# A change to a kernel

A Trainium2 kernel in Tile. Each change is traced through the code before it is run; then its result is given, and at the end why.

## The inputs

From the reference program:

~~~python
D_MODEL = 2048
BATCH = 1
SEQ = 256
DEPTH = 1
DEC_BATCH = 8
DEC_SEQ = 1
PAST_LEN = 2048
PAGE_SIZE = 128
N_MLSTM_HEADS = 4
MLSTM_DK = D_MODEL // 8
MLSTM_DV = D_MODEL // 4
MLSTM_QK = N_MLSTM_HEADS * MLSTM_DK
MLSTM_V = N_MLSTM_HEADS * MLSTM_DV
MLSTM_CHUNK = 64
HEAD_DIM = 64
N_Q_HEADS = D_MODEL // HEAD_DIM
N_KV_HEADS = 4
GROUP = N_Q_HEADS // N_KV_HEADS
ATT_Q = N_Q_HEADS * HEAD_DIM
ATT_KV = N_KV_HEADS * HEAD_DIM
WINDOW = 128
ROT_DIM = HEAD_DIM // 4
ROPE_THETA = 500000.0
D_FF = 11 * D_MODEL // 4
CONV_WIDTH = 3
EPS = 1e-6
D_IN = 2 * MLSTM_QK + 2 * MLSTM_V + 2 * N_MLSTM_HEADS + ATT_Q + 2 * ATT_KV + 2 * D_MODEL
kernel_name = "hybrid_mlstm_swa_sink_convffn_step"
_drawn_inputs = setup_inputs
def setup_inputs(seed: int = 0) -> dict:
    key = jax.random.key(seed)
    ks = jax.random.split(key, 24)
    f32 = jnp.float32
    L = DEPTH
    def nrm(k, shape, s):
        return jax.random.normal(k, shape, f32) * s
    return {
        "x_prompt": nrm(ks[0], (BATCH, SEQ, D_MODEL), 1.0),
        "x_sample": nrm(ks[1], (DEC_BATCH, DEC_SEQ, D_MODEL), 1.0),
        "state_mlstm_c": nrm(ks[2], (L, DEC_BATCH, N_MLSTM_HEADS, MLSTM_DV, MLSTM_DK), 0.1),
        "state_mlstm_n": nrm(ks[3], (L, DEC_BATCH, N_MLSTM_HEADS, MLSTM_DK), 0.1),
        "state_mlstm_m": nrm(ks[4], (L, DEC_BATCH, N_MLSTM_HEADS), 0.5),
        "cache_swa_k": nrm(ks[5], (L, DEC_BATCH, WINDOW, N_KV_HEADS, HEAD_DIM), 1.0),
        "cache_swa_v": nrm(ks[6], (L, DEC_BATCH, WINDOW, N_KV_HEADS, HEAD_DIM), 1.0),
        "state_ffn_conv": nrm(ks[7], (L, DEC_BATCH, CONV_WIDTH - 1, 2 * D_FF), 1.0),
        "g_pre_mix": 1.0 + nrm(ks[8], (L, D_MODEL), 0.05),
        "w_in": nrm(ks[9], (L, D_MODEL, D_IN), D_MODEL ** -0.5),
        "b_if": jnp.concatenate([-1.0 + nrm(ks[10], (L, N_MLSTM_HEADS), 0.1),
                                 3.0 + nrm(ks[11], (L, N_MLSTM_HEADS), 0.1)], axis=-1),
        "attn_sinks": nrm(ks[12], (L, N_Q_HEADS), 0.5),
        "w_branch_a": nrm(ks[13], (L, MLSTM_V, D_MODEL), MLSTM_V ** -0.5),
        "w_branch_b": nrm(ks[14], (L, ATT_Q, D_MODEL), ATT_Q ** -0.5),
        "w_out": nrm(ks[15], (L, D_MODEL, D_MODEL), D_MODEL ** -0.5),
        "g_post_mix": 1.0 + nrm(ks[16], (L, D_MODEL), 0.05),
        "g_pre_ffn": 1.0 + nrm(ks[17], (L, D_MODEL), 0.05),
        "w_up": nrm(ks[18], (L, D_MODEL, 2 * D_FF), D_MODEL ** -0.5),
        "w_conv": nrm(ks[19], (L, CONV_WIDTH, 2 * D_FF), CONV_WIDTH ** -0.5),
        "b_conv": nrm(ks[20], (L, 2 * D_FF), 0.02),
        "w_down": nrm(ks[21], (L, D_FF, D_MODEL), D_FF ** -0.5),
        "g_post_ffn": 1.0 + nrm(ks[22], (L, D_MODEL), 0.05),
    }
def setup_inputs(seed=0):
    import zlib
    import numpy as np
    out = dict(_drawn_inputs(seed))
    spreads = {}
    factors = {'attn_sinks': 4.85, 'b_conv': 3.44}
    for name, (base, spread) in spreads.items():
        noise = np.random.default_rng([zlib.crc32(name.encode()), seed]).standard_normal(out[name].shape)
        drawn = base * np.exp(spread * noise) if base else spread * noise
        out[name] = __import__('jax').numpy.asarray(drawn.astype(out[name].dtype))
    for name, factor in factors.items():
        out[name] = (out[name] * factor).astype(out[name].dtype)
    return out
~~~

## The kernel

This version passes the check below. Parts that the changes do not touch are left out, as marked.

~~~python
from contextlib import ExitStack
import numpy as np
import concourse.bacc as bacc
import concourse.bass as bass
import concourse.tile as tile
from concourse import mybir
from concourse.bass_utils import run_bass_kernel_spmd
F32 = mybir.dt.float32
F32R = mybir.dt.float32r
AF = mybir.ActivationFunctionType
ALU = mybir.AluOpType
AX = mybir.AxisListType
NOSYNC = mybir.DependencyInfo(mybir.DependencyClass.NoSync, mybir.DependencyReason.DATA)
PSUM = bass.MemoryType.PSUM
D = 2048
TP = 256
NB = 8
NT = TP + NB
KT = D // 128
DFF = 5632
FT = DFF // 128
EPS = 1e-6
PAST = 2048
NEG = -1.0e30
C_COS, C_SIN, C_MASK, C_UO, C_MGT, C_NEG3, C_SNK, C_SNKS, C_LEN = 0, 264, 528, 912, 1168, 1296, 1680, 1712, 1714
F_W, F_PAST, F_LEN = 0, 88 * 4, 88 * 4 + 88 * 16
def build(tc, a, o):
    nc = tc.nc
    V, S, G, T = nc.vector, nc.scalar, nc.gpsimd, nc.tensor
    with ExitStack() as ctx:
        wp = ctx.enter_context(tc.tile_pool(name="wp", bufs=3))
        up = ctx.enter_context(tc.tile_pool(name="up", bufs=28))
        cp = ctx.enter_context(tc.tile_pool(name="cp", bufs=6))
        kp = ctx.enter_context(tc.tile_pool(name="kp", bufs=1))
        tp = ctx.enter_context(tc.tile_pool(name="tp", bufs=2))
        pa = ctx.enter_context(tc.tile_pool(name="pa", bufs=4, space=PSUM))
        pm = ctx.enter_context(tc.tile_pool(name="pm", bufs=4, space=PSUM))
        dr = ctx.enter_context(tc.tile_pool(name="dr", bufs=1, space=bass.MemoryType.DRAM))
        def u(dt=F32, shape=(128, 4, NT), nm="u"):
            return up.tile(list(shape), dt, tag="u", name=nm)
        def cslot(shape, nm="cs"):
            return cp.tile(list(shape), F32, tag="c", name=nm)
        def bank(nm="m"):
            return pm.tile([128, 512], F32, tag="m", name=nm)
        def tmp(nm, shape=(128, NT), bufs=2, tag=None, dt=F32):
            return tp.tile(list(shape), dt, tag=tag or nm, name=nm, bufs=bufs)
        running, waiting = [], []
        clock = [0, 0]
        latest = [None, None]
        def paced(ins, engine):
            tc.add_manual_dep(ins.ins, latest[engine].ins.name, NOSYNC, reason="paced")
        def step():
            clock[0] += 1
            if waiting and clock[0] >= clock[1]:
                gen, gap = waiting.pop(0)
                clock[1] = clock[0] + gap
                running.append(gen)
            for gen in list(running):
                if next(gen, 1):
                    running.remove(gen)
        def launch(gen, gap=0):
            waiting.append((gen, gap))
        def drain():
            while running or waiting:
                clock[1] = 0
                step()
        def product(src, n, xh, xl, K, cuts=None, ahead=None):
            ps = [pa.tile([128, 512], F32, tag="a", name="acc") for _ in range(n)]
            if cuts is None:
                cuts = list(range(0, K, 8 // n)) + [K]
            for k0, k1 in zip(cuts, cuts[1:]):
                kn = k1 - k0
                if ahead:
                    ahead(k0, k1)
                with tc.high_priority(0 if ahead else 4000):
                    raw = wp.tile([128, 8, 128], F32, tag="raw", name="raw")
                    wh = wp.tile([128, 8, 128], F32R, tag="wh", name="wh")
                    wl = wp.tile([128, 8, 128], F32R, tag="wl", name="wl")
                    m = n * kn
                    nc.sync.dma_start(out=raw[:, :m, :].rearrange("p (n k) c -> p n k c", n=n),
                                      in_=src[:, :, k0:k0 + kn, :].rearrange("n p k c -> p n k c"))
                    latest[0] = S.copy(out=wh[:, :m, :], in_=raw[:, :m, :])
                    latest[1] = V.tensor_sub(out=wl[:, :m, :], in0=raw[:, :m, :], in1=wh[:, :m, :].bitcast(F32))
                for i in range(n):
                    for k in range(kn):
                        kt, w = k0 + k, i * kn + k
                        h, l = xh[kt // 4][:, kt % 4, :], xl[kt // 4][:, kt % 4, :]
                        T.matmul(ps[i][:, :NT], wh[:, w, :], h, start=kt == 0, stop=False)
                        T.matmul(ps[i][:, :NT], wh[:, w, :], l, start=False, stop=False)
                        T.matmul(ps[i][:, :NT], wl[:, w, :], h, start=False, stop=kt == K - 1)
                if kn == 8:
                    step()
            return [p[:, :NT] for p in ps]
        def one(src, j, xh, xl, K=KT):
            return product(src[j:j + 1], 1, xh, xl, K)[0]
        def split(hi, lo, src):
            S.copy(out=hi, in_=src)
            V.tensor_sub(out=lo, in0=src, in1=hi.bitcast(F32))
        xh, xl = [u(F32R, nm="xh") for _ in range(4)], [u(F32R, nm="xl") for _ in range(4)]
        xr = [u(nm="xr") for _ in range(4)]
        gv = kp.tile([128, 4, 16], F32, name="gv")
        WT = a["w_in"]
        T_QM, T_KM, T_VM, T_OM, T_QA, T_KA, T_GA, T_GB = 0, 8, 16, 32, 48, 64, 68, 84
        onec = kp.tile([128, 1], F32, name="onec")
        V.memset(onec, 1.0)
        epsc = kp.tile([128, 1], F32, name="epsc")
        V.memset(epsc, EPS)
        warm = tmp("warm", (128, NT), tag="t3", dt=F32R)
        V.memset(warm.bitcast(F32), 0.0)
        S.activation(out=tmp("w1", (128, 1)), in_=onec, func=AF.Sqrt)
        wb = bank("warm")
        for i in range(18):
            T.matmul(wb[:, :NT], warm[:, 0:128], warm, start=i == 0, stop=i == 17)
        def squares(ps, sq, k, n):
            for t, t0 in enumerate((0, 128, NT - 128)):
                T.matmul(ps[:, t:t + 1], sq[:, t0:t0 + 128], onec, start=k == 0 and t == 0, stop=k == n - 1 and t == 2,
                         skip_group_check=True)
        pend = []
        xacc = u(shape=(128, 2, NT), nm="xacc")
        def flush_squares():
            for k0, k1 in pend:
                xc = xr[k0 // 4][:, k0 % 4:k0 % 4 + k1 - k0, :]
                if k1 <= 2:
                    S.activation(out=xacc[:, k0:k1, :], in_=xc, func=AF.Square)
                else:
                    sq = u(shape=(128, 2, NT), nm="sq")
                    S.activation(out=sq, in_=xc, func=AF.Square)
                    V.tensor_add(out=xacc, in0=xacc, in1=sq)
            pend.clear()
        def load_x(k0, k1):
            nc.sync.dma_start(out=xr[k0 // 4][:, k0 % 4:k0 % 4 + k1 - k0, :], in_=a["x"][:, k0:k1, :])
            if k0 == 0:
                nc.sync.dma_start(out=gv, in_=a["g"])
            for k in range(k0, k1):
                xk, gk = xr[k // 4][:, k % 4, :], gv[:, 0, k:k + 1]
                hi, lo = xh[k // 4][:, k % 4, :], xl[k // 4][:, k % 4, :]
                S.activation(out=hi, in_=xk, func=AF.Copy, scale=gk)
                V.scalar_tensor_tensor(out=lo, in0=xk, scalar=gk, in1=hi.bitcast(F32),
                                       op0=ALU.mult, op1=ALU.subtract)
            flush_squares()
            pend.append((k0, k1))
        psk = product(WT[T_KA:T_KA + 4], 4, xh, xl, KT, [0, 1, 2, 4, 6, 8, 10, 12, 14, 16], load_x)
        flush_squares()
        kc = kp.tile([128, 256], F32, name="kc")
        ident, ones = kc[:, 0:128], kc[:, 128:256]
        kt_ = kp.tile([128, C_LEN], F32, tag="kbig", name="katt")
        bif = kp.tile([4, 2], F32, name="bif")
        ms = kp.tile([8, 4], F32, name="ms")
        d8 = kp.tile([8, 8], F32, name="d8")
# ... lines 150 to 156 left out
        UO = kt_[:, C_UO:C_UO + 256]
        snk, snks = kt_[:, C_SNK:C_SNK + 32], kt_[:, C_SNKS:C_SNKS + 1]
        kr_ = kp.tile([128, 768], F32R, tag="sA", name="kr_")
        Mgt_r, NEG_r, id_r, ones_r = kr_[:, 0:128], kr_[:, 128:512], kr_[:, 512:640], kr_[:, 640:768]
        V.tensor_copy(out=kr_[:, 0:512], in_=kt_[:, C_MGT:C_MGT + 512])
        V.tensor_copy(out=kr_[:, 512:768], in_=kc)
        def rstd_from(sqs, nm, ahead=5000):
            with tc.high_priority(ahead):
                ps = bank("rs")
                for i, sq in enumerate(sqs):
                    squares(ps, sq, i, len(sqs))
                q = tmp("rq", (128, 16), tag="rq")
                v, r, w = q[:, 0:3], q[:, 3:6], q[:, 6:9]
                S.activation(out=r, in_=ps[:, 0:3], func=AF.Sqrt, scale=1.0 / D, bias=epsc)
                V.tensor_scalar(out=v, in0=ps[:, 0:3], scalar1=1.0 / D, scalar2=EPS, op0=ALU.mult, op1=ALU.add)
                V.reciprocal(out=r, in_=r)
                V.tensor_mul(out=w, in0=r, in1=r)
                V.scalar_tensor_tensor(out=w, in0=w, scalar=-0.5, in1=v, op0=ALU.mult, op1=ALU.mult)
                V.scalar_tensor_tensor(out=r, in0=w, scalar=1.5, in1=r, op0=ALU.add, op1=ALU.mult)
                pb = bank("rb")[:, :NT]
                for t, (c0, c1, i0) in enumerate(((0, 128, 0), (128, 256, 0), (256, NT, 120))):
                    T.matmul(pb[:, c0:c1], r[:, t:t + 1].to_broadcast([128, 128]), ident[:, i0:i0 + c1 - c0],
                             start=True, stop=True)
                if not nm:
                    return pb
                sb = kp.tile([128, NT], F32, tag="rstd", name=nm)
                S.copy(out=sb, in_=pb)
                return sb
        def load_sqrt(src):
            S.activation(out=tmp("w1", (128, 1)), in_=src, func=AF.Sqrt)
        rstd = rstd_from([xacc[:, 0, :], xacc[:, 1, :]], "rstd")
        rot = list(range(8, 16)) + list(range(0, 8)) + list(range(16, 32))
        V.tensor_mul(out=cosT, in0=cosT, in1=rstd)
        V.tensor_mul(out=sinT, in0=sinT, in1=rstd)
        def rope(dst, src):
            kr, sh = tmp("kr", tag="t1"), tmp("sh", tag="t2")
            V.stream_shuffle(out=sh, in_=src, mask=rot)
            V.tensor_mul(out=kr, in0=src, in1=cosT)
            G.tensor_mul(out=sh, in0=sh, in1=sinT)
            G.tensor_add(out=dst, in0=kr, in1=sh)
        KZh, KZl = ([u(F32R, (128, 2, 2, 256), nm) for _ in range(2)] for nm in ("KZh", "KZl"))
        VHL = u(F32R, (128, 2, 4, 128), "VHL")
        kraw, kro = u(nm="kraw"), u(nm="kro")
        kvs = kp.tile([128, 4, NB], F32, name="kvs")
        for f in range(4):
            S.copy(out=kraw[:, f, :], in_=psk[f])
        for f in range(2):
            G.memset(KZh[f].bitcast(F32), 0.0)
            G.memset(KZl[f].bitcast(F32), 0.0)
        for f in range(2):
            rope(kro[:, f, :], kraw[:, f, :])
            for h in range(2):
                src = kro[64 * h:64 * h + 64, f, 0:TP]
                for par in range(2):
                    S.copy(out=KZh[f][64 * par:64 * par + 64, h, par, :], in_=src)
                for par in range(2):
                    V.tensor_sub(out=KZl[f][64 * par:64 * par + 64, h, par, :], in0=src,
                                 in1=KZh[f][64 * h:64 * h + 64, h, h, :].bitcast(F32))
        G.dma_start(out=o["k_new"], in_=kro[:, 0:2, 128:NT])
        for f in range(2):
            V.tensor_mul(out=kro[:, 2 + f, :], in0=kraw[:, 2 + f, :], in1=rstd)
            b = bank("vt")
            for t in range(2):
                T.transpose(b[:, 128 * t:128 * t + 128], kro[:, 2 + f, 128 * t:128 * t + 128], ident)
# ... lines 221 to 223 left out
        G.dma_start(out=o["v_new"], in_=kro[:, 2:4, 128:NT])
        V.tensor_copy(out=kvs, in_=kro[:, :, TP:NT])
# ... lines 226 to 384 left out
        ps = pa.tile([128, 512], F32, tag="a", name="acc")[:, :NT]
        for k0 in (0, 8):
            with tc.high_priority(4000):
                raw = wp.tile([128, 8, 128], F32, tag="raw", name="raw")
                wg = wp.tile([128, 8, 128], F32R, tag="wh", name="wh")
# ... lines 390 to 397 left out
        R_I, R_LF = gr[0:4, 0, :], gr[0:4, 1, :]
        t0, t1, t2, t3 = (gt[0:4, i, :] for i in range(4))
        rows = kp.tile([128, 4, 256], F32R, tag="sB", name="rows")
        G.memset(rows.bitcast(F32), 0.0)
        S.copy(out=t1, in_=ps[64:68, :])
        S.copy(out=t2, in_=ps[96:100, :])
        V.tensor_add(out=R_I, in0=ps[0:4, :], in1=t1)
        V.tensor_mul(out=R_I, in0=R_I, in1=rstd[0:4, :])
        V.tensor_scalar(out=R_I, in0=R_I, scalar1=bif[:, 0:1], scalar2=None, op0=ALU.add)
        V.tensor_add(out=t0, in0=ps[32:36, :], in1=t2)
        V.tensor_mul(out=t0, in0=t0, in1=rstd[0:4, :])
        gc = kp.tile([128, 4, 4], F32, name="gc")
        gch = kp.tile([128, 2, 4], F32R, name="gch")
        gcl = kp.tile([128, 2, 4], F32, name="gcl")
        sel = kp.tile([128, 4, 128], F32R, tag="sC", name="sel")
        for h in range(4):
            V.tensor_copy(out=sel[:, h, :], in_=ident[:, h:h + 1].to_broadcast([128, 128]))
        wd = kp.tile([128, 2, 4, 8], F32, name="wd")
        st = kp.tile([8, 4, 4], F32, name="st")
        mnew, wi, dc, em = (st[:, i, :] for i in range(4))
        def gates():
# ... lines 419 to 426 left out
            V.tensor_sub(out=t1, in0=t1, in1=t3)
            V.scalar_tensor_tensor(out=R_LF, in0=t0, scalar=0.0, in1=t1, op0=ALU.min, op1=ALU.add)
            yield
            V.tensor_tensor_scan(out=t0[:, 0:TP], data0=R_LF[:, 0:TP], data1=R_I[:, 0:TP], initial=0.0,
                                 op0=ALU.add, op1=ALU.max)
            G.dma_start(out=o["m_p"], in_=t0[:, TP - 1:TP])
            S.activation(out=t1[:, 0:TP], in_=t0[:, 0:TP], func=AF.Exp, scale=-1.0)
            V.tensor_scalar(out=t0[:, 0:TP], in0=t0[:, 0:TP], scalar1=-1.0, scalar2=None, op0=ALU.mult)
            split(rows[0:4, 0, :], rows[0:4, 1, :], t0[:, 0:TP])
            split(rows[0:4, 2, :], rows[0:4, 3, :], t1[:, 0:TP])
            yield
            yield
            yield
            b = bank("gt")
            for q, row in enumerate((R_I, R_LF)):
                for blk in range(2):
                    T.transpose(b[:, 8 * q + 4 * blk:8 * q + 4 * blk + 4], row[:, 128 * blk:128 * blk + 128], ident[0:4, 0:4])
                T.transpose(b[0:8, 16 + 4 * q:20 + 4 * q], row[:, TP:NT], ident[0:4, 0:4])
            gs = kp.tile([8, 2, 4], F32, name="gs")
# ... lines 446 to 448 left out
            lfm = kp.tile([8, 4], F32, name="lfm")
# ... lines 450 to 453 left out
            V.tensor_sub(out=dc, in0=lfm, in1=mnew)
            V.tensor_scalar(out=em, in0=mnew, scalar1=-1.0, scalar2=None, op0=ALU.mult)
            S.activation(out=st[:, 1:4, :], in_=st[:, 1:4, :], func=AF.Exp)
            dx = kp.tile([8, 2, 4, 8], F32, name="dx")
            for q, row in enumerate((wi, dc)):
                V.tensor_mul(out=dx[:, q], in0=row.unsqueeze(2).to_broadcast([8, 4, 8]),
                             in1=d8.unsqueeze(1).to_broadcast([8, 4, 8]))
            yield
            yield
            yield
            b = bank("gb8")
            T.matmul(b[:, 0:64], ones[0:8, :], dx.rearrange("p q h b -> p (q h b)"), start=True, stop=True)
            V.tensor_copy(out=wd, in_=b[:, 0:64].rearrange("p (q h b) -> p q h b", q=2, h=4))
        running.append(gates())
        Bp = []
        for c in range(4):
            t = u(nm="Bp")
            for i in range(4):
                ps = one(WT, T_GB + 4 * c + i, xh, xl)
                V.tensor_mul(out=t[:, i, :], in0=ps, in1=rstd)
            Bp.append(t)
        kqd = dr.tile([4, NB, 512], F32, name="kqd")
        ns = up.tile([8, 4, 256], F32, tag="u", name="ns")
        G.dma_start(out=ns, in_=a["n"])
        hmh, hml, wvs = [], [], []
        hS = kp.tile([128, 16, NB], F32, name="hS")
        oS = kp.tile([128, 16, NB], F32, name="oS")
        rds = kp.tile([128, 4, NB], F32, name="rds")
        wv = kp.tile([128, 16, NB], F32, name="wv")
        def qk_products(hd):
            qk = u(nm="qk")
            for i in range(2):
                ps = one(WT, T_QM + 2 * hd + i, xh, xl)
                V.tensor_mul(out=qk[:, i, :], in0=ps, in1=rstd)
            for i in range(2):
                ps = one(WT, T_KM + 2 * hd + i, xh, xl)
                V.scalar_tensor_tensor(out=qk[:, 2 + i, :], in0=ps, scalar=0.0625, in1=rstd,
                                       op0=ALU.mult, op1=ALU.mult)
            return qk
        def decay(hd, qk, box):
            b = bank("kq8")
            for i in range(4):
                T.transpose(b[0:8, 128 * i:128 * i + 128], qk[:, i, TP:NT], ident)
# ... lines 497 to 499 left out
            G.dma_start(out=kqd[hd], in_=kq8)
            b = bank("ktk")
            for t in range(2):
                for i in range(2):
                    T.transpose(b[:, 256 * t + 128 * i:256 * t + 128 * i + 128],
                                qk[:, 2 + i, 128 * t:128 * t + 128], ident)
            ktk = u(shape=(128, 2, 256), nm="ktk")
            S.copy(out=ktk, in_=b.rearrange("p (t d) -> p t d", t=2))
            wk = u(F32R, (128, 1024), nm="wk")
            Bh, Bl = wk[:, 0:384], wk[:, 384:768]
            for dst, src in ((Bh, gch.bitcast(F32)), (Bl, gcl)):
                V.tensor_scalar(out=dst[:, 0:256], in0=UO, scalar1=src[:, 0, hd:hd + 1], scalar2=None, op0=ALU.mult)
                V.tensor_scalar(out=dst[:, 256:384], in0=UO[:, 0:128], scalar1=src[:, 1, hd:hd + 1], scalar2=None,
                                op0=ALU.mult)
            yield
            yield
            Gb, Sb = bank("G"), bank("S")
            T.matmul(Gb[:, 0:384], Mgt_r, Bh, start=True, stop=False)
            T.matmul(Gb[:, 0:384], Mgt_r, Bl, start=False, stop=False)
            T.matmul(Gb[:, 0:384], id_r, NEG_r, start=False, stop=False)
            T.matmul(Gb[:, 128:256], ones_r, Bh[:, 256:384], start=False, stop=False)
            T.matmul(Gb[:, 128:256], ones_r, Bl[:, 256:384], start=False, stop=False)
            for x in range(2):
                T.matmul(Gb[:, 0:256], sel[:, hd, :], rows[:, x, :], start=False, stop=False)
            for x in range(2):
                T.matmul(Gb[:, 256:384], sel[:, hd, :], rows[:, x, 128:256], start=False, stop=x == 1)
            for i in range(2):
                T.matmul(Sb[:, 0:256], qk[:, 2 + i, 0:128], qk[:, i, 0:256], start=i == 0, stop=i == 1)
            for i in range(2):
                T.matmul(Sb[:, 256:384], qk[:, 2 + i, 128:256], qk[:, i, 128:256], start=i == 0, stop=i == 1)
            W = u(shape=(128, 1024), nm="W")
# ... lines 531 to 537 left out
            for t, (c0, wc) in enumerate(((256, 255), (640, 383))):
                hi, lo, wc = Rh[:, c0:c0 + 256], Rl[:, c0:c0 + 256], W[:, wc:wc + 1]
                S.activation(out=hi, in_=ktk[:, t, :], func=AF.Copy, scale=wc)
                V.scalar_tensor_tensor(out=lo, in0=ktk[:, t, :], scalar=wc, in1=hi.bitcast(F32),
                                       op0=ALU.mult, op1=ALU.subtract)
            nh = ns[:, hd, :]
            dn = tmp("dn", (8, 12))
            den, dd = dn[:, 0:1], dn[:, 4:12]
            V.tensor_scalar(out=nh, in0=nh, scalar1=dc[:, hd:hd + 1], scalar2=None, op0=ALU.mult)
            V.scalar_tensor_tensor(out=nh, in0=kq8[:, 256:512], scalar=wi[:, hd:hd + 1], in1=nh,
                                   op0=ALU.mult, op1=ALU.add)
            V.tensor_tensor_reduce(out=nj, in0=nh, in1=kq8[:, 0:256], scale=1.0, scalar=0.0, op0=ALU.mult,
                                   op1=ALU.add, accum_out=den)
            S.activation(out=den, in_=den, func=AF.Abs)
            V.tensor_max(out=den, in0=den, in1=em[:, hd:hd + 1])
            V.reciprocal(out=den, in_=den)
            V.tensor_scalar(out=dd, in0=d8, scalar1=den, scalar2=None, op0=ALU.mult)
            yield
            yield
            Db, nb = bank("den"), bank("n")
            for x, r in enumerate((Rh, Rl)):
                T.matmul(Db[:, 0:256], ones_r, r[:, 0:256], start=x == 0, stop=False)
                T.matmul(Db[:, 128:256], ones_r, r[:, 512:640], start=False, stop=x == 1)
            for x in range(2):
                T.matmul(Db[:, 256:512], sel[:, hd, :], rows[:, 2 + x, :], start=x == 0, stop=x == 1)
            for x, r in enumerate((Rh, Rl)):
                for c0 in (256, 640):
                    T.matmul(nb[:, 0:256], ones_r, r[:, c0:c0 + 256], start=x == 0 and c0 == 256,
                             stop=x == 1 and c0 == 640)
            T.matmul(nb[:, 256:264], ones[0:8, :], dd, start=True, stop=True)
            V.tensor_copy(out=rds[:, hd, :], in_=nb[:, 256:264])
# ... lines 569 to 573 left out
            V.reciprocal(out=rden, in_=rden)
            box += [Rh, Rl, rden]
        def memory(hd, vT, box):
            vh, vl = u(F32R, (128, 2, 512), "vh"), u(F32R, (128, 2, 512), "vl")
            for t in range(2):
                b = bank("vtk")
                for i in range(4):
                    T.transpose(b[:, 128 * i:128 * i + 128], vT[:, i, 128 * t:128 * t + 128], ident)
                split(vh[:, t, :], vl[:, t, :], b)
            V.tensor_mul(out=wv[:, 4 * hd:4 * hd + 4, :], in0=vT[:, :, TP:NT],
                         in1=wd[:, 0, hd, :].unsqueeze(1).to_broadcast([128, 4, 8]))
            wvs.append(hd)
            yield
            while len(box) < 3:
                yield
            Rh, Rl, rden = box[:3]
            h, cf = u(shape=(128, 4, 256), nm="h"), u(shape=(128, 4, 256), nm="cf")
            yield
            for j in range(4):
                b = bank("nc")
                dv = slice(128 * j, 128 * j + 128)
                for x, (vv, r) in enumerate(((vh, Rh), (vh, Rl), (vl, Rh))):
                    T.matmul(b, vv[:, 0, dv], r[:, 0:512], start=x == 0, stop=False)
                    T.matmul(b[:, 128:512], vv[:, 1, dv], r[:, 512:896], start=False, stop=x == 2)
                V.tensor_mul(out=h[:, j, :], in0=b[:, 0:256], in1=rden)
                S.copy(out=cf[:, j, :], in_=b[:, 256:512])
                yield
            G.dma_start(out=o["c_p"][hd], in_=cf)
            while len(box) < 4:
                yield
            so = box[3]
            V.tensor_mul(out=h, in0=h, in1=so[:, :, 0:TP])
            split(hmh[hd][:, :, 0:TP], hml[hd][:, :, 0:TP], h)
        nums = [kp.tile([128, 4, NB], F32, name=f"num{h}") for h in range(2)]
        def load_state(i):
            hd, bi = divmod(i, NB)
            if bi % 2 == 0:
                kb = cslot((128, 2, 512), "kb")
                G.dma_start(out=kb, in_=kqd[hd, bi:bi + 2, :].partition_broadcast(128))
                kbs.append(kb)
            Ct = cslot((128, 4, 256), "Ct")
            G.dma_start(out=Ct, in_=a["c"][hd, bi])
            cts.append(Ct)
        kbs, cts = [], []
        def states():
            for i in range(4 * NB):
                hd, bi = divmod(i, NB)
                num = nums[hd % 2]
                while len(wvs) <= hd:
                    yield
                if i == 0:
                    load_state(0)
                    for _ in range(3):
                        yield
                if i + 1 < 4 * NB:
                    while len(wvs) <= (i + 1) // NB:
                        yield
                    load_state(i + 1)
                kb, Ct = kbs[i // 2][:, bi % 2, :], cts[i]
                paced(S.activation(out=Ct, in_=Ct, func=AF.Copy, scale=wd[:, 1, hd, bi:bi + 1]), 0)
                for j in range(4):
                    V.scalar_tensor_tensor(out=Ct[:, j, :], in0=kb[:, 256:512], scalar=wv[:, 4 * hd + j, bi:bi + 1],
                                           in1=Ct[:, j, :], op0=ALU.mult, op1=ALU.add)
                    cj = tmp("cj", (128, 256), tag="t2")
                    V.tensor_tensor_reduce(out=cj, in0=Ct[:, j, :], in1=kb[:, 0:256], scale=1.0, scalar=0.0,
                                           op0=ALU.mult, op1=ALU.add, accum_out=num[:, j, bi:bi + 1])
                G.dma_start(out=o["c_s"][hd, bi], in_=Ct)
                if bi == NB - 1:
                    V.tensor_mul(out=hS[:, 4 * hd:4 * hd + 4, :], in0=num,
                                 in1=rds[:, hd, :].unsqueeze(1).to_broadcast([128, 4, 8]))
                for _ in range(3):
                    yield
            V.tensor_mul(out=hS, in0=hS, in1=oS)
            for hd in range(4):
                split(hmh[hd][:, :, TP:NT], hml[hd][:, :, TP:NT], hS[:, 4 * hd:4 * hd + 4, :])
        qk = qk_products(0)
        drain()
        for c in range(4):
            paced(S.activation(out=Bp[c], in_=Bp[c], func=AF.Sigmoid), 0)
        boxes = [[] for _ in range(4)]
        running.append(decay(0, qk, boxes[0]))
        for j in range(16):
            ps = one(a["wb"], j, hah, hal)
            V.tensor_mul(out=Bp[j // 4][:, j % 4, :], in0=ps, in1=Bp[j // 4][:, j % 4, :])
        running.append(states())
        for hd in range(4):
            if hd:
                qk = qk_products(hd)
                running.append(decay(hd, qk, boxes[hd]))
            vT = u(nm="vT")
            for i in range(4):
                ps = one(WT, T_VM + 4 * hd + i, xh, xl)
                V.tensor_mul(out=vT[:, i, :], in0=ps, in1=rstd)
            hmh.append(u(F32R, nm="hmh"))
            hml.append(u(F32R, nm="hml"))
            running.append(memory(hd, vT, boxes[hd]))
            so = u(nm="so")
            for i in range(4):
                ps = one(WT, T_OM + 4 * hd + i, xh, xl)
                V.tensor_mul(out=so[:, i, :], in0=ps, in1=rstd)
            S.activation(out=so, in_=so, func=AF.Sigmoid)
            V.tensor_copy(out=oS[:, 4 * hd:4 * hd + 4, :], in_=so[:, :, TP:NT])
            boxes[hd].append(so)
        ga = []
        for c in range(4):
            t = u(nm="ga")
            for i in range(4):
                ps = one(WT, T_GA + 4 * c + i, xh, xl)
                V.tensor_mul(out=t[:, i, :], in0=ps, in1=rstd)
            S.activation(out=t, in_=t, func=AF.Sigmoid)
            ga.append(t)
        drain()
        G.dma_start(out=o["n_s"], in_=ns)
        xs = []
        for c in range(4):
            t = cslot((128, 4, NT), "xs")
            G.dma_start(out=t, in_=a["x"][:, 4 * c:4 * c + 4, :])
            xs.append(t)
        fk = kp.tile([128, F_LEN], F32, tag="kbig", name="fk")
        G.dma_start(out=fk, in_=a["fk"])
        cw = fk[:, 0:352].rearrange("p (f w) -> p f w", w=4)
        past = fk[:, F_PAST:F_LEN].rearrange("p (f b w) -> p f b w", b=NB, w=2)
        pc = kp.tile([128, 88, NB], F32, tag="sA", name="pc")
        up_p = kp.tile([128, 88, 2], F32, tag="sC", name="up_p")
        pc2 = u(shape=(128, 88, NB), nm="pc2")
        G.tensor_mul(out=pc, in0=past[:, :, :, 0], in1=cw[:, :, 0:1].to_broadcast([128, 88, NB]))
        G.tensor_mul(out=pc2, in0=past[:, :, :, 1], in1=cw[:, :, 1:2].to_broadcast([128, 88, NB]))
        G.tensor_add(out=pc, in0=pc, in1=pc2)
        G.tensor_copy(out=past[:, :, :, 0], in_=past[:, :, :, 1])
        mxh, mxl = [], []
        for c in range(4):
            hi, lo = u(F32R, nm="mxh"), u(F32R, nm="mxl")
            for i in range(4):
                ps = one(a["wa"], 4 * c + i, hmh, hml)
                V.tensor_mul(out=ga[c][:, i, :], in0=ps, in1=ga[c][:, i, :])
                V.tensor_add(out=ga[c][:, i, :], in0=ga[c][:, i, :], in1=Bp[c][:, i, :])
                split(hi[:, i, :], lo[:, i, :], ga[c][:, i, :])
            mxh.append(hi)
            mxl.append(lo)
        def normed(w, K, xh, xl, gi, nm):
            acc = tmp("nacc", bufs=1)
            outs, last = [], []
            for j in range(16):
                if j % 4 == 0:
                    t = u(nm=nm)
                    outs.append(t)
                ps = one(w, j, xh, xl, K)
                sq = acc if j == 0 else tmp("nsq", tag="t2", bufs=2)
                with tc.high_priority(5000 if j == 15 else 0):
                    S.activation(out=sq, in_=ps, func=AF.Square)
                if j == 12:
                    load_sqrt(sq[:, 0:1])
                S.activation(out=t[:, j % 4, :], in_=ps, func=AF.Copy, scale=gv[:, gi, j:j + 1])
                if j >= 14:
                    last.append(sq)
                elif j:
                    G.tensor_add(out=acc, in0=acc, in1=sq)
            return outs, rstd_from([acc] + last, None)
        mog, r1 = normed(a["wo"], KT, mxh, mxl, 1, "mog")
        h2h, h2l = [u(F32R, nm="h2h") for _ in range(4)], [u(F32R, nm="h2l") for _ in range(4)]
        acc2 = u(shape=(128, 2, NT), nm="acc2")
        sq2 = [u(shape=(128, 4, NT), nm="sq2") for _ in range(3)]
        r1b = r1.unsqueeze(1).to_broadcast([128, 2, NT])
        with tc.high_priority(5000):
            for k0, k1 in ((0, 1), (1, 2), (2, 4), (4, 6), (6, 8), (8, 10), (10, 12), (12, 14), (14, 16)):
                m, x2 = (t[k0 // 4][:, k0 % 4:k0 % 4 + k1 - k0, :] for t in (mog, xs))
                V.tensor_mul(out=m, in0=m, in1=r1b[:, 0:k1 - k0, :])
                (V if k1 <= 4 else G).tensor_add(out=x2, in0=x2, in1=m)
                for k in range(k0, k1):
                    gk = gv[:, 2, k:k + 1]
                    xk, hi, lo = (t[k // 4][:, k % 4, :] for t in (xs, h2h, h2l))
                    S.activation(out=hi, in_=xk, func=AF.Copy, scale=gk)
                    V.scalar_tensor_tensor(out=lo, in0=xk, scalar=gk, in1=hi.bitcast(F32),
                                           op0=ALU.mult, op1=ALU.subtract)
        for c in range(8):
            x2 = xs[c // 2][:, 2 * (c % 2):2 * (c % 2) + 2, :]
            if c == 0:
                S.activation(out=acc2, in_=x2, func=AF.Square)
            else:
                sq = sq2[(c - 1) // 2 % 3][:, 2 * ((c - 1) % 2):2 * ((c - 1) % 2) + 2, :]
                S.activation(out=sq, in_=x2, func=AF.Square)
                G.tensor_add(out=acc2, in0=acc2, in1=sq)
        yh, yl = [], []
        Eb = kp.tile([128, 4, 2 + NT], F32, tag="sB", name="E")
        E = [Eb[:, i, :] for i in range(4)]
        V.memset(Eb[:, :, 0:2], 0.0)
        def conv(f, ps, e, nm):
            V.tensor_mul(out=e[:, 2:2 + NT], in0=ps, in1=r2)
            return conv2(f, e, nm)
        def conv2(f, e, nm):
            G.tensor_copy(out=up_p[:, f, :], in_=e[:, 256:258])
            G.tensor_copy(out=past[:, f, :, 1], in_=e[:, 258:266])
            c = tmp(nm, tag=nm)
            V.tensor_scalar(out=c, in0=e[:, 2:2 + NT], scalar1=cw[:, f, 2:3], scalar2=cw[:, f, 3:4],
                            op0=ALU.mult, op1=ALU.add)
            V.scalar_tensor_tensor(out=c[:, 0:TP], in0=e[:, 1:1 + TP], scalar=cw[:, f, 1:2], in1=c[:, 0:TP],
                                   op0=ALU.mult, op1=ALU.add)
            V.scalar_tensor_tensor(out=c[:, 0:TP], in0=e[:, 0:TP], scalar=cw[:, f, 0:1], in1=c[:, 0:TP],
                                   op0=ALU.mult, op1=ALU.add)
            V.tensor_add(out=c[:, TP:NT], in0=c[:, TP:NT], in1=pc[:, f, :])
            return c
        r2 = None
        for j in range(FT):
            if j % 4 == 0:
                yh.append(u(F32R, nm="yh"))
                yl.append(u(F32R, nm="yl"))
            if j == 0:
                first = product(a["wu"][0:4], 4, h2h, h2l, KT)
                for e, ps in zip(E, first):
                    S.copy(out=e[:, 2:2 + NT], in_=ps)
                first = [e[:, 2:2 + NT] for e in E]
                first.append(one(a["wu"], 4, h2h, h2l))
                r2 = rstd_from([acc2[:, 0, :], acc2[:, 1, :]], "r2", 0)
            pg = first[2 * j] if j < 3 else one(a["wu"], 2 * j, h2h, h2l)
            cg = conv(j, pg, E[2 * (j % 2)], "t1")
            S.activation(out=cg, in_=cg, func=AF.Gelu_apprx_tanh)
            pv = first[2 * j + 1] if j < 2 else one(a["wu"], 2 * j + 1, h2h, h2l)
            cv = conv(FT + j, pv, E[2 * (j % 2) + 1], "t2")
            V.tensor_mul(out=cv, in0=cv, in1=cg)
            split(yh[-1][:, j % 4, :], yl[-1][:, j % 4, :], cv)
            if j % 22 == 21:
                for q in (0, FT):
                    fs = slice(q + j - 21, q + j + 1)
                    G.dma_start(out=o["conv_s"][:, fs], in_=past[:, fs])
        G.dma_start(out=o["conv_p"], in_=up_p)
        fo, r3 = normed(a["wdn"], FT, yh, yl, 3, "fog")
        r3b = r3.unsqueeze(1).to_broadcast([128, 2, NT])
        for c in range(8):
            k0 = 2 * (c % 2)
            f, x2 = fo[c // 2][:, k0:k0 + 2, :], xs[c // 2][:, k0:k0 + 2, :]
            V.tensor_mul(out=f, in0=f, in1=r3b)
            (G if c in (0, 2, 4, 5, 6) else V).tensor_add(out=f, in0=f, in1=x2)
            nc.sync.dma_start(out=o["y"][:, 2 * c:2 * c + 2, :], in_=f)
def tiles(w):
    k, n = w.shape
    return np.ascontiguousarray(w.reshape(k // 128, 128, n // 128, 128).transpose(2, 1, 0, 3))
def fold(v):
    return np.ascontiguousarray(v.reshape(v.shape[:-1] + (v.shape[-1] // 128, 128)))
def host_inputs(i):
# ... lines 813 to 815 left out
    A = {}
# ... lines 817 to 823 left out
    A["wa"], A["wb"], A["wo"] = (tiles(i[n][0]) for n in ("w_branch_a", "w_branch_b", "w_out"))
    wu = tiles(i["w_up"][0])
    A["wu"] = wu.reshape(2, FT, 128, 16, 128).transpose(1, 0, 2, 3, 4).reshape(88, 128, 16, 128)
    A["wdn"] = tiles(i["w_down"][0])
    g = np.stack([i[n][0] for n in ("g_pre_mix", "g_post_mix", "g_pre_ffn", "g_post_ffn")])
# ... lines 829 to 850 left out
    U = (r[:, None] <= r[None]).astype(f)
# ... lines 852 to 854 left out
    katt = np.concatenate([np.tile(cos, (2, 1)), np.tile(sin, (2, 1)), mask, U, np.ones((128, 128), f), Mgt, negt,
                           np.zeros((128, 128), f), negt,
                           np.tile(sk[None], (128, 1)), np.tile(sk, 4)[:, None], np.zeros((128, 1), f)], 1)
# ... lines 858 to 862 left out
OUTS = {"y": (128, 16, NT), "c_p": (4, 128, 4, 256), "n_p": (4, 256), "m_p": (4, 1),
# ... lines 864 to 887 left out
def kernel(**inputs):
    arrays = host_inputs({k: np.asarray(v) for k, v in inputs.items()})
    nc = bacc.Bacc("TRN2", target_bir_lowering=False, num_devices=1)
    a = {k: nc.dram_tensor("in_" + k, v.shape, mybir.dt.from_np(v.dtype), kind="ExternalInput").ap()
         for k, v in arrays.items()}
    o = {k: nc.dram_tensor("out_" + k, s, F32, kind="ExternalOutput").ap() for k, s in OUTS.items()}
    with tile.TileContext(nc) as tc:
        build(tc, a, o)
    r = run_bass_kernel_spmd(nc, [{"in_" + k: v for k, v in arrays.items()}], core_ids=[0])
    return host_outputs({k: r.results[0]["out_" + k] for k in OUTS})
~~~

## The check

Each version is built for the chip and then run in the instruction-level simulator with its race detector on. The run must end, and the outputs must be finite and agree with the reference within bounds. A version can fail by a data race, a semaphore race, a deadlock, NaN or inf, wrong values, a read of memory that it has not written, or a refusal by the build. The simulator fills memory that was never written with NaN and refuses most reads of bytes that still belong to an earlier tile. Tile gives a tile its slot at its first write; tiles of one tag take their slots in the order in which the code first writes them, while other ready work may be reordered; a deadlock over slots is found when the kernel is built.

## Change 1, to the kernel above

~~~diff
--- before.py
+++ after.py
@@ -46,9 +46,9 @@
             return tp.tile(list(shape), dt, tag=tag or nm, name=nm, bufs=bufs)
         running, waiting = [], []
         clock = [0, 0]
-        latest = [None, None]
-        def paced(ins, engine):
-            tc.add_manual_dep(ins.ins, latest[engine].ins.name, NOSYNC, reason="paced")
+        latest, chain = [None, None], []
+        def paced(ins, first):
+            tc.add_manual_dep(ins.ins, first.ins.name, NOSYNC, reason="paced")
         def step():
             clock[0] += 1
             if waiting and clock[0] >= clock[1]:
@@ -64,7 +64,7 @@
             while running or waiting:
                 clock[1] = 0
                 step()
-        def product(src, n, xh, xl, K, cuts=None, ahead=None):
+        def product(src, n, xh, xl, K, cuts=None, ahead=None, behind=()):
             ps = [pa.tile([128, 512], F32, tag="a", name="acc") for _ in range(n)]
             if cuts is None:
                 cuts = list(range(0, K, 8 // n)) + [K]
@@ -81,6 +81,9 @@
                                       in_=src[:, :, k0:k0 + kn, :].rearrange("n p k c -> p n k c"))
                     latest[0] = S.copy(out=wh[:, :m, :], in_=raw[:, :m, :])
                     latest[1] = V.tensor_sub(out=wl[:, :m, :], in0=raw[:, :m, :], in1=wh[:, :m, :].bitcast(F32))
+                    if k0 == 4:
+                        for w, b in zip(latest, behind):
+                            paced(w, b)
                 for i in range(n):
                     for k in range(kn):
                         kt, w = k0 + k, i * kn + k
@@ -167,12 +170,12 @@
                     squares(ps, sq, i, len(sqs))
                 q = tmp("rq", (128, 16), tag="rq")
                 v, r, w = q[:, 0:3], q[:, 3:6], q[:, 6:9]
-                S.activation(out=r, in_=ps[:, 0:3], func=AF.Sqrt, scale=1.0 / D, bias=epsc)
+                first = S.activation(out=r, in_=ps[:, 0:3], func=AF.Sqrt, scale=1.0 / D, bias=epsc)
                 V.tensor_scalar(out=v, in0=ps[:, 0:3], scalar1=1.0 / D, scalar2=EPS, op0=ALU.mult, op1=ALU.add)
                 V.reciprocal(out=r, in_=r)
                 V.tensor_mul(out=w, in0=r, in1=r)
                 V.scalar_tensor_tensor(out=w, in0=w, scalar=-0.5, in1=v, op0=ALU.mult, op1=ALU.mult)
-                V.scalar_tensor_tensor(out=r, in0=w, scalar=1.5, in1=r, op0=ALU.add, op1=ALU.mult)
+                chain[:] = [first, V.scalar_tensor_tensor(out=r, in0=w, scalar=1.5, in1=r, op0=ALU.add, op1=ALU.mult)]
                 pb = bank("rb")[:, :NT]
                 for t, (c0, c1, i0) in enumerate(((0, 128, 0), (128, 256, 0), (256, NT, 120))):
                     T.matmul(pb[:, c0:c1], r[:, t:t + 1].to_broadcast([128, 128]), ident[:, i0:i0 + c1 - c0],
@@ -475,7 +478,7 @@
         kqd = dr.tile([4, NB, 512], F32, name="kqd")
         ns = up.tile([8, 4, 256], F32, tag="u", name="ns")
         G.dma_start(out=ns, in_=a["n"])
-        hmh, hml, wvs = [], [], []
+        hmh, hml, wvs, finals = [], [], [], []
         hS = kp.tile([128, 16, NB], F32, name="hS")
         oS = kp.tile([128, 16, NB], F32, name="oS")
         rds = kp.tile([128, 4, NB], F32, name="rds")
@@ -589,16 +592,34 @@
             Rh, Rl, rden = box[:3]
             h, cf = u(shape=(128, 4, 256), nm="h"), u(shape=(128, 4, 256), nm="cf")
             yield
+            terms = ((vh, Rh), (vh, Rl), (vl, Rh))
+            late = hd == 3
             for j in range(4):
                 b = bank("nc")
                 dv = slice(128 * j, 128 * j + 128)
-                for x, (vv, r) in enumerate(((vh, Rh), (vh, Rl), (vl, Rh))):
-                    T.matmul(b, vv[:, 0, dv], r[:, 0:512], start=x == 0, stop=False)
-                    T.matmul(b[:, 128:512], vv[:, 1, dv], r[:, 512:896], start=False, stop=x == 2)
+                n = 256 if late else 512
+                for x, (vv, r) in enumerate(terms):
+                    T.matmul(b[:, 0:n], vv[:, 0, dv], r[:, 0:n], start=x == 0, stop=False)
+                    T.matmul(b[:, 128:n], vv[:, 1, dv], r[:, 512:384 + n], start=False, stop=x == 2)
                 V.tensor_mul(out=h[:, j, :], in0=b[:, 0:256], in1=rden)
-                S.copy(out=cf[:, j, :], in_=b[:, 256:512])
+                if not late:
+                    S.copy(out=cf[:, j, :], in_=b[:, 256:512])
                 yield
-            G.dma_start(out=o["c_p"][hd], in_=cf)
+            def final():
+                for j in range(0, 4, 2):
+                    b = bank("cf")
+                    for i in range(2):
+                        dv = slice(128 * (j + i), 128 * (j + i) + 128)
+                        for x, (vv, r) in enumerate(terms):
+                            for t, c0 in enumerate((256, 640)):
+                                T.matmul(b[:, 256 * i:256 * i + 256], vv[:, t, dv], r[:, c0:c0 + 256],
+                                         start=x + t == 0, stop=x + t == 3)
+                    S.copy(out=cf[:, j:j + 2, :], in_=b.rearrange("p (i d) -> p i d", i=2))
+                G.dma_start(out=o["c_p"][hd], in_=cf)
+            if late:
+                finals.append(final)
+            else:
+                G.dma_start(out=o["c_p"][hd], in_=cf)
             while len(box) < 4:
                 yield
             so = box[3]
@@ -630,7 +651,7 @@
                         yield
                     load_state(i + 1)
                 kb, Ct = kbs[i // 2][:, bi % 2, :], cts[i]
-                paced(S.activation(out=Ct, in_=Ct, func=AF.Copy, scale=wd[:, 1, hd, bi:bi + 1]), 0)
+                paced(S.activation(out=Ct, in_=Ct, func=AF.Copy, scale=wd[:, 1, hd, bi:bi + 1]), latest[0])
                 for j in range(4):
                     V.scalar_tensor_tensor(out=Ct[:, j, :], in0=kb[:, 256:512], scalar=wv[:, 4 * hd + j, bi:bi + 1],
                                            in1=Ct[:, j, :], op0=ALU.mult, op1=ALU.add)
@@ -649,7 +670,7 @@
         qk = qk_products(0)
         drain()
         for c in range(4):
-            paced(S.activation(out=Bp[c], in_=Bp[c], func=AF.Sigmoid), 0)
+            paced(S.activation(out=Bp[c], in_=Bp[c], func=AF.Sigmoid), latest[0])
         boxes = [[] for _ in range(4)]
         running.append(decay(0, qk, boxes[0]))
         for j in range(16):
@@ -728,13 +749,16 @@
                     last.append(sq)
                 elif j:
                     G.tensor_add(out=acc, in0=acc, in1=sq)
+            for final in finals:
+                final()
+            finals.clear()
             return outs, rstd_from([acc] + last, None)
         mog, r1 = normed(a["wo"], KT, mxh, mxl, 1, "mog")
         h2h, h2l = [u(F32R, nm="h2h") for _ in range(4)], [u(F32R, nm="h2l") for _ in range(4)]
         acc2 = u(shape=(128, 2, NT), nm="acc2")
         sq2 = [u(shape=(128, 4, NT), nm="sq2") for _ in range(3)]
         r1b = r1.unsqueeze(1).to_broadcast([128, 2, NT])
-        with tc.high_priority(5000):
+        with tc.high_priority(3000):
             for k0, k1 in ((0, 1), (1, 2), (2, 4), (4, 6), (6, 8), (8, 10), (10, 12), (12, 14), (14, 16)):
                 m, x2 = (t[k0 // 4][:, k0 % 4:k0 % 4 + k1 - k0, :] for t in (mog, xs))
                 V.tensor_mul(out=m, in0=m, in1=r1b[:, 0:k1 - k0, :])
@@ -778,7 +802,7 @@
                 yh.append(u(F32R, nm="yh"))
                 yl.append(u(F32R, nm="yl"))
             if j == 0:
-                first = product(a["wu"][0:4], 4, h2h, h2l, KT)
+                first = product(a["wu"][0:4], 4, h2h, h2l, KT, behind=chain)
                 for e, ps in zip(E, first):
                     S.copy(out=e[:, 2:2 + NT], in_=ps)
                 first = [e[:, 2:2 + NT] for e in E]
~~~

### Trace

1. The diff, hunk by hunk.
 - `latest, chain = [None, None], []`; `paced(ins, first)` now takes an instruction instead of an engine index.
 - `product(..., behind=())`: at `k0 == 4`, NoSync edges go on the weight copy and on the weight subtraction (tags raw, wh, wl).
 - `rstd_from` stores its Sqrt and its last `scalar_tensor_tensor` in `chain`.
 - `finals` list added.
 - `memory`: for `hd == 3`, bank "nc" is used only in columns 0:256. The state part (`cf`, two banks "cf" of tag m, the `c_p` DMA) moves into a closure.
 - Two `paced` call sites pass `latest[0]`.
 - `normed` calls the closures before its `rstd_from`. The h2h block drops from priority 5000 to 3000.
 - The first wu product gets `behind=chain`.

2. `paced`. Both printed calls pass `latest[0]`, the return value of `S.copy`, set by every product since psk. The old body resolved index 0 to the same object at the same time, so the edges are unchanged. Part of `sample_attention` is left out; no unseen call is assumed.

3. `behind`. With n=4, K=16, cuts are 0,2,...,16, so `k0 == 4` is the third chunk. `zip(latest, behind)` pairs the Scalar copy with the Scalar Sqrt, and the Vector subtraction with the Vector `scalar_tensor_tensor`. Each pair is on one engine, which suits a NoSync edge. For all other products `behind` is `()`. The loop name `w` is rebound by `kt, w = k0 + k, i * kn + k` before use.

4. Which `chain`? Before `product(a["wu"][0:4], ...)` the last `rstd_from` was the one in `normed(a["wo"], ...)`. The r2 call, which rewrites the list, comes after the product has been traced. Could the edge close a cycle? The r1 chain needs wo tile 15's product, the squares, `acc` and bank "rs". None needs a wu weight. The third wu chunk has wh/wl slots released by wo matmuls. Chunks 0 and 1 hold the other slots until h2h exists, and h2h needs r1, not chunk 2. No cycle.

5. Priority 3000 against the weights' 4000. Weight work may go ahead of h2h, but three slots per tag bound it, and then the h2h instructions are the ready ones. Data dependencies are unchanged, so only timing moves.

6. The late numerator, `n = 256`. First matmul: `b[:, 0:256]` from `r[:, 0:256]`. Second: `b[:, 128:256]` from `r[:, 512:640]`, since 384+256=640. For n=512 the slices are 0:512 and 512:896, the old ones. Old columns 0:256 received exactly those two terms for each x. `start` is on x=0's first, which covers all 256 columns, so no stale column is read by `in0=b[:, 0:256]`.

7. The late state. Old columns 256:512 received `vv[:,0]` with `r[:,256:512]` and `vv[:,1]` with `r[:,640:896]`. New: t=0 uses c0=256, t=1 uses c0=640, over the same three terms. First trip j=0, i=0: dv 0:128, bank columns 0:256; i=1: dv 128:256, columns 256:512. Last trip j=2: dv 256:384 and 384:512. `x + t == 0` holds only at (0,0); `x + t == 3` only at (2,1).

8. Does the second `start` in the bank damage columns 0:256? The Trainium skill's PSUM page says `first_mm` clears bits of the whole bank over the written quadrants, not data, and harms only a group still open. Group i=0 has issued all six matmuls, so its sums stay. The copy reads `(128,2,256)` into `cf[:, j:j+2, :]`, equal shapes, Scalar from PSUM to SBUF. Operands are F32R as before, 256 columns within a bank.

9. Does the closure exist and hold the right values? Each generator call has its own `hd`, `vh`, `vl`, `Rh`, `Rl`, `cf`; hd is 3. `finals.append(final)` is reached before the generator ends, and `drain()` finishes it before the mix and `normed`. `finals.clear()` stops a second run in the wdn `normed`. Heads 0 to 2 still write c_p in place.

10. Slots of tag u, 28 in all: could longer lives deadlock? The vh, vl, Rh, Rl of head 3 now live until `final`. The lines allocating Rh and Rl are left out; each is 896 columns wide and a slot has 1056, so two slots are assumed. Products of K=16 step twice. `memory(3)` does h at steps 3 to 6 of the so products and resumes past `len(box) < 4` at step 9, inside the first ga product. There the live tiles are xh 4, xl 4, ns 1, Bp 4, hmh/hml 8, the retained 4, h and so: 27. The old code had cf too, 28. It fits.

11. Next the ga phase: h and so are released after step 9. Base 4+4+1+4+8 = 21, plus 4 retained = 25. ga[0], ga[1], ga[2] reach 28. ga[3] would be the 29th, while xh and xl are still needed by the c=3 products. Old code had 21+4 = 25 here. What can free a slot?

12. Candidates: hmh/hml and Bp wait for the wa products, which come after ga; the retained four wait for `final`, traced later still. Another is ns. Its last writers are in `decay(3)`, which was appended before the v products of head 3 and finished within those steps. Its only further access is `G.dma_start(out=o["n_s"], in_=ns)`, traced after `drain()` but without dependency on ga, on states or on any first write of tag u. It is ready work and may be ordered ahead of the stalled ga[3] write. It allocates no slot. So ns is released and ga[3] takes its slot: 28 of 28. If the scheduler pulls that DMA forward, the stall is on timing only.

13. Could states or pacing block that DMA? The Ct activations carry NoSync edges to weight copies, which may wait behind ga[3] for wh slots and accumulator banks. The n_s DMA has no such edge, and its queue order is fixed by the scheduler from ready instructions, so it need not sit behind the c_s stores. No cycle is found.

14. After ga[3] the products free xh and xl, 8 slots, for pc2. In the mix, c=0: hmh/hml 8, Bp 4, ga 4, pc2 1, mx 2, retained 4 = 23; later trips gain two mx tiles and free a Bp and a ga. In `normed`: mx 8, mog 4, retained 4, cf 1 = 17. h2h and h2l add 8 = 25, by which time mx is releasable; acc2 and sq2 follow. cf's first write is traced after mog and before h2h, so its ordering creates no wait on a later tile.

15. Tag m, 4 banks: the two "cf" banks are first written before "rs" and "rb". Each is released by a Scalar copy into cf, which has a slot by step 14. The "rs" bank may wait a little but nothing in `final` needs r1. The slow path of `last` and `acc` uses tags nacc and t2, untouched.

16. Weighing. Arithmetic, PSUM groups, edges and lifetimes all close. The riskiest point is the 29-against-28 count at ga[3], closed by the independent `G.dma_start(out=o["n_s"], in_=ns)`; a build-time slot deadlock is the possible failure if that store is not pulled forward. Late reads of vh, vl, Rh, Rl are covered because Tile releases a tile only after all its accessors. The forecast is that the version passes.

Verdict before the run: it passes the check (chance of passing: 79 in 100).

### Result

The version passed the check.

## Why change 1 passed

A near version deadlocked:

~~~text
DeadlockException: Deadlock detected!
Tile h_8369 (needed by I-8410, InstTensorTensor from kernel.py::605) is waiting for a slot of tag 'u' of pool 'up' (bufs=28); all of that tag's slots are held by Bp_2089, Bp_2498, Bp_2839, Bp_3226, Rh_7025, Rh_8043, Rl_7026, Rl_8044, W_8039, hmh_5220, hmh_6228, hmh_7251, hml_5221, hml_6229, hml_7252, so_8271, vh_7285, vh_8303, vl_7286, vl_8304, xh_78, xh_79, xh_80, xh_81, xl_82, xl_83, xl_84, xl_85.
Tile acc_8914 (needed by I-8921, InstMatmult from kernel.py::92) is waiting for a slot of tag 'a' of pool 'pa' (bufs=4); all of that tag's slots are held by acc_8627, acc_8692, acc_8770, acc_8850.
[cut]
~~~

From that version to this one:

~~~diff
--- before.py
+++ after.py
@@ -12,5 +12,4 @@
 AX = mybir.AxisListType
 NOSYNC = mybir.DependencyInfo(mybir.DependencyClass.NoSync, mybir.DependencyReason.DATA)
-LATE = 2
 PSUM = bass.MemoryType.PSUM
 D = 2048
@@ -595,5 +594,5 @@
             yield
             terms = ((vh, Rh), (vh, Rl), (vl, Rh))
-            late = hd >= LATE
+            late = hd == 3
             for j in range(4):
                 b = bank("nc")
~~~

The tightest place is tag `u` of pool `up`, with 28 slots. A late head keeps its `vh`, `vl`, `Rh` and `Rl` until `final`, which is called only inside the first `normed`, after all `ga` products. `late = hd == 3` limits that to four slots.

When `ga[3]` is live the count is xh and xl 8, Bp 4, hmh and hml 8, retained 4, ga 4: exactly 28. If all of these are still held, `ns` must be gone by then. The near message does not list `ns` among the holders, so its store `G.dma_start(out=o["n_s"], in_=ns)` had been scheduled early there.

With `LATE = 2` and `late = hd >= LATE`, head 2 keeps four more. The message lists 28 holders when head 3's `h_8369` waits: xh and xl 8, Bp 4, hmh and hml 6, two heads' vh, vl, Rh, Rl 8, W 1, so 1. Head 2's four wait for `final`. `so` is freed after `h` is used, and the last reads of xh and xl are in later `ga` products. W probably holds `rden`, whose lines are left out. The four held `acc` tiles are likely products whose evacuation into `ga` is queued behind `h`.

In the passing version the same moment has 24 holders, and `h` is the 25th. The deciding rule, that a tile keeps its slot until its last access, comes from the code and the message.

On a chip. No chip run of this version is shown, and a pass in the simulator leaves that open.

The trace in hindsight. The forecast was right. One side count is false: step 10 gives the old code 28 tiles at step 9. There the old code no longer held `vh`, `vl`, `Rh` and `Rl`, since their last matmuls come before the writes of head 3's `hmh` and `hml`, so its count was at most 24, and step 11's 25 for the old code rightly leaves the four out. The forecast does not rest on that number. Steps 10 to 12 decided it: four retained tiles, then a full pool at `ga[3]`. The near message has no `ns` among its holders, which supports step 12, and the pass settles the stall left open in steps 12 and 16. Step 10 assumed slots of tag `u` for `Rh` and `Rl`, whose allocations are left out; the message confirms them. It did not count head 3's `W`, which the message shows held when `h` is first written; with it the passing version still has only 25 tiles there. Steps 6 to 8 on columns and `start` flags hold, within the simulator's check.

To carry over. When a change defers the last reader of pooled tiles past later allocations, multiply the retained tiles by the number of deferred heads and recount the pool at each first write before the deferred code runs.
